# A change to a kernel

A Trainium2 kernel in Tile. Each change is traced through the code before it is run; then its result is given, and at the end why.

## The inputs

From the reference program:

~~~python
D_MODEL = 1024
BATCH = 1
SEQ = 1024
DEPTH = 2
HEAD_DIM = 64
ROPE_THETA = 10000.0
NORM_EPS = 1e-6
BLOCK = 128
NEG_INF = -1e30
A_Q_HEADS = 6
A_KV_HEADS = 2
A_WINDOW = 128
A_WIDTH = A_Q_HEADS * HEAD_DIM
B_HEADS = 6
B_Q_RANK = 384
B_KV_RANK = 256
B_NOPE = 64
B_ROPE = 32
B_V = 64
B_WIDTH = B_HEADS * B_V
C_GROUPS = 4
C_GROUP_DIM = 64
C_WIDTH = C_GROUPS * C_GROUP_DIM
C_CHUNK = 128
MIX_WIDTH = A_WIDTH + B_WIDTH + C_WIDTH
IN_SIZES = (A_WIDTH, A_KV_HEADS * HEAD_DIM, A_KV_HEADS * HEAD_DIM,
            B_Q_RANK, B_KV_RANK, B_ROPE, C_WIDTH, C_WIDTH)
IN_COLS = A_WIDTH + 2 * A_KV_HEADS * HEAD_DIM + B_Q_RANK + B_KV_RANK + B_ROPE + 2 * C_WIDTH
FFN_HIDDEN = ((8 * D_MODEL // 3 + 255) // 256) * 256
N_MOD = 6
kernel_name = "hybrid_parallel_swa_mla_sgu_block"
_first_inputs = setup_inputs
_narrow_inputs = setup_inputs
~~~

The reference program's inputs, by name, type and shape:

~~~text
x: float32 [1, 1024, 1024]
c: float32 [1, 1024]
positions: int32 [1, 1024]
ada_w: float32 [2, 1024, 6144]
ada_b: float32 [2, 6144]
norm1_w: float32 [2, 1024]
w_in: float32 [2, 1024, 1824]
a_sinks: float32 [2, 6]
b_q_norm_w: float32 [2, 384]
b_w_uq: float32 [2, 384, 576]
b_kv_norm_w: float32 [2, 256]
b_w_ukv: float32 [2, 256, 768]
c_ln_w: float32 [2, 256]
c_ln_b: float32 [2, 256]
c_w_s: float32 [2, 4, 128, 128]
c_b_s: float32 [2, 4, 128]
out_norm_w: float32 [2, 1024]
w_out: float32 [2, 1024, 1024]
norm2_w: float32 [2, 1024]
w_gate_up: float32 [2, 1024, 5632]
w_down: float32 [2, 2816, 1024]
final_norm_w: float32 [1024]
~~~

## The kernel

This version passes the check below. Parts that the changes do not touch are left out, as marked.

~~~python
from contextlib import ExitStack
import concourse.bass as bass
import concourse.tile as tile
from concourse import mybir
from concourse.masks import make_identity
from concourse._compat import with_exitstack
F32 = mybir.dt.float32
F32R = mybir.dt.float32r
I32 = mybir.dt.int32
AF = mybir.ActivationFunctionType
ALU = mybir.AluOpType
AX = mybir.AxisListType
P = 128
S = 1024
D = 1024
NT = S // P
KD = D // P
DEPTH = 2
EPS = 1e-6
NEG = -1e30
FFN = 2816
NM = FFN // P
NJ = NM // 2
GROUPS = ((0, 1, 2), (3, 4), (5, 6, 7), (8, 9, 10))
IN_COLS = 1824
INV64 = [1.0, 0.749894202, 0.562341332, 0.421696514, 0.316227764, 0.237137362, 0.177827939,
         0.133352146, 0.100000001, 0.0749894157, 0.0562341288, 0.0421696492, 0.0316227786,
         0.0237137359, 0.0177827943, 0.0133352149, 0.00999999978, 0.00749894232, 0.00562341325,
         0.00421696482, 0.00316227786, 0.00237137382, 0.00177827943, 0.00133352145, 0.00100000005,
         0.000749894185, 0.000562341302, 0.000421696488, 0.000316227786, 0.000237137385,
         0.00017782794, 0.00013335215]
INV32 = [1.0, 0.562341332, 0.316227764, 0.177827939, 0.100000001, 0.0562341288, 0.0316227786,
         0.0177827943, 0.00999999978, 0.00562341325, 0.00316227786, 0.00177827943, 0.00100000005,
         0.000562341302, 0.000316227786, 0.00017782794]
NF = len(INV64) + len(INV32)
INV_2PI = 0.15915494309189535
MAGIC = 12582912.0
PI2_1 = 6.28125
PI2_2 = 0.0019350051879882812
PI2_3 = 3.019916050561733e-07
PI = 3.1415925
R_N1, R_N2, R_AB, R_ON, R_BQ, R_BKV, R_BS, R_END = 0, 8, 16, 64, 72, 75, 77, 81
NE = 3
TPL = 0
BGA = (0, 0, 1, 1, 1, 1, 0, 0)
BGU = (1, 1, 1, 1, 1, 1, 1, 1)
BGP = (1, 1, 1, 1, 1, 1, 1, 1)
DY1, DY2 = 0, 0
NG = 30
NW = 12
NR = 4
NS = 4
NAD = 3
@with_exitstack
def tile_trunk(ctx, tc, x, c, positions, ada_w, ada_b, norm1_w, w_in, a_sinks, b_q_norm_w, b_w_uq,
               b_kv_norm_w, b_w_ukv, c_ln_w, c_ln_b, c_w_s, c_b_s, out_norm_w, w_out,
               norm2_w, w_gate_up, w_down, final_norm_w, out):
    nc = tc.nc
    ACT, DVE, POOL, PE, DMA = nc.scalar, nc.vector, nc.gpsimd, nc.tensor, nc.sync
    cst = ctx.enter_context(tc.tile_pool(name="cst", bufs=1))
    gp = ctx.enter_context(tc.tile_pool(name="gp", bufs=NG))
    sp = ctx.enter_context(tc.tile_pool(name="sp", bufs=NS))
    tp = ctx.enter_context(tc.tile_pool(name="tp", bufs=32))
    dr = ctx.enter_context(tc.tile_pool(name="dr", bufs=1, space=bass.MemoryType.DRAM))
    uid = [0]
    def nm(s):
        uid[0] += 1
        return f"{s}_{uid[0]}"
    ps_ctx = ctx.enter_context(ExitStack())
    ps_pool = {}
    def psum_banks(singles, pairs):
        ps_ctx.close()
        ps_pool.clear()
        for key, n in (("a", singles), ("b", pairs)):
            if n:
                ps_pool[key] = ps_ctx.enter_context(tc.tile_pool(
                    name=nm("ps"), bufs=n, space=bass.MemoryType.PSUM, reuse_waits="tile"))
    def G(shape, dt=F32, name="g"):
        return gp.tile(shape, dt, tag="g", name=nm(name), bufs=NG)
    def W(shape, dt=F32R, name="w"):
        return gp.tile(shape, dt, tag="w", name=nm(name), bufs=NW)
    def R(shape, dt=F32, name="r"):
        return gp.tile(shape, dt, tag="r", name=nm(name), bufs=NR)
    def SM(shape, dt=F32, name="s"):
        return sp.tile(shape, dt, tag="s", name=nm(name))
    def TN(w=8, name="t"):
        t = tp.tile([P, 8], F32, tag="t", name=nm(name))
        return t[:, :w]
    def PA(name="pa"):
        return ps_pool["a"].tile([P, 512], F32, tag="a", name=nm(name))
    def PB(name="pb"):
        return ps_pool["b"].tile([P, 2, 512], F32, tag="b", name=nm(name))
    def f32(t):
        return t.bitcast(F32)
    def mm3(ps, lh, ll, rh, rl, start, stop, more=False):
        PE.matmul(ps, lh, rh, start=start, stop=False, skip_group_check=more)
        PE.matmul(ps, lh, rl, start=False, stop=False, skip_group_check=more)
        PE.matmul(ps, ll, rh, start=False, stop=stop, skip_group_check=more)
    def sub(eng, out_, a, b):
        eng.tensor_tensor(out=out_, in0=a, in1=b, op=ALU.subtract)
    def split(src, h, lo):
        ACT.copy(out=h, in_=src)
        sub(DVE, lo, src, f32(h))
    def split_scaled(src, h, lo, col):
        ACT.activation(out=h, in_=src, func=AF.Identity, scale=col)
        DVE.scalar_tensor_tensor(out=lo, in0=src, scalar=col, in1=f32(h), op0=ALU.mult, op1=ALU.subtract)
    def AD(name="ad", shape=(P, 512), dt=F32):
        return sp.tile(list(shape), dt, tag="ad", name=nm(name), bufs=NAD)
    def chunk(ap, k):
        return ap[:, k * P:(k + 1) * P]
    psum_banks(8, 0)
    ident = cst.tile([P, P], F32, name="ident")
    make_identity(nc, ident)
    ones = cst.tile([P, P], F32, name="ones")
    POOL.memset(ones, 1.0)
    mhalf = cst.tile([P, 8], F32, name="mhalf")
    POOL.memset(mhalf, -0.5)
    maskA = cst.tile([P, 256], F32, name="maskA")
    POOL.memset(maskA, 0.0)
    POOL.affine_select(out=maskA[:, 0:128], in_=maskA[:, 0:128], pattern=[[1, 128]], base=0,
                       channel_multiplier=-1, compare_op=ALU.is_gt, fill=NEG)
    POOL.affine_select(out=maskA[:, 128:256], in_=maskA[:, 128:256], pattern=[[-1, 128]], base=0,
                       channel_multiplier=1, compare_op=ALU.is_ge, fill=NEG)
    def rstd(dst, ss, n, w=1):
        v = TN(w, "ms")
        POOL.tensor_scalar(out=v, in0=ss, scalar1=1.0 / n, scalar2=EPS, op0=ALU.mult, op1=ALU.add)
        POOL.tensor_tensor(out=dst, in0=v, in1=mhalf[:, :w], op=ALU.pow)
    inv = cst.tile([P, NF], F32, name="inv")
    for i, v in enumerate(INV64 + INV32):
        POOL.memset(inv[:, i:i + 1], v)
    crow = SM([P, 128], F32, "crow")
    DMA.dma_start(out=crow[:8, :], in_=c[0].rearrange("(r f) -> r f", f=P))
    pt = PA("ct")
    PE.transpose(pt[:, :8], crow[:8, :], ident[:8, :8])
    cact = cst.tile([P, 8], F32, name="cact")
    ACT.activation(out=cact, in_=pt[:, :8], func=AF.Silu)
    def run(gen, n=1):
        for _ in range(n):
            if next(gen, "end") == "end":
                return False
        return True
    def drain(gen):
        while run(gen):
            pass
    def rms_apply(xt, arow, shrow, eng=POOL):
        ss = TN(1, "ss")
        rs = TN(1, "rs")
        xn = G([P, D], F32, "xn")
        ACT.activation(out=xn, in_=xt, func=AF.Square, accum_out=ss)
        rstd(rs, ss, D)
        DVE.scalar_tensor_tensor(out=xn, in0=xt, scalar=rs, in1=arow, op0=ALU.mult, op1=ALU.mult)
        if shrow is not None:
            eng.tensor_tensor(out=xn, in0=xn, in1=shrow, op=ALU.add)
        return xn
    x0, xT0 = {}, {}
    def load_x0(t):
        x0[t] = G([P, D], F32, "x")
        DMA.dma_start(out=x0[t], in_=x[0, t * P:(t + 1) * P, :])
    def normalise(xt):
        ss = TN(1, "ss")
        rs = TN(1, "rs")
        xn = G([P, D], F32, "xn")
        ACT.activation(out=xn, in_=xt, func=AF.Square, accum_out=ss)
        rstd(rs, ss, D)
        ACT.activation(out=xn, in_=xt, func=AF.Identity, scale=rs)
        return xn
    vrow = SM([P, 128], F32, "vrow")
    for i, src in enumerate((ada_b[0, 0:D], ada_b[0, D:2 * D], norm1_w[0])):
        DMA.dma_start(out=vrow[8 * i:8 * i + 8, :], in_=src.rearrange("(r f) -> r f", f=P))
# ... lines 170 to 178 left out
    vcol = cst.tile([P, 24], F32, name="vcol")
    DVE.tensor_copy(out=vcol, in_=pt[:, :24])
    acc0 = {j: G([P, D], F32, "acc0") for j in (1, 0)}
    for j in (1, 0):
        DVE.tensor_scalar(out=acc0[j], in0=raws0[j, 0], scalar1=cact[:, 0:1], scalar2=None, op0=ALU.mult)
    for t in range(NE):
        xn = normalise(x0.pop(t))
# ... lines 186 to 191 left out
    mod0 = cst.tile([P, 16], F32, name="mod0")
    for k in range(1, KD):
        for j in (1, 0):
            DVE.scalar_tensor_tensor(out=acc0[j], in0=raws0[j, k], scalar=cact[:, k:k + 1], in1=acc0[j],
                                     op0=ALU.mult, op1=ALU.add)
    for j in (1, 0):
        for hf in range(2):
# ... lines 199 to 204 left out
    DVE.scalar_tensor_tensor(out=mod0[:, 8:16], in0=mod0[:, 8:16], scalar=1.0, in1=vcol[:, 16:24],
                             op0=ALU.add, op1=ALU.mult)
    cols = []
    sint = cst.tile([P, NT, NF], F32, name="sint")
    cost = cst.tile([P, NT, NF], F32, name="cost")
    def after(dst, src):
        DVE.tensor_copy(out=dst[0:1, 0:1], in_=src[0:1, 0:1])
    def setup_rest(late):
        rows = []
        for l in range(DEPTH):
            rt = G([P, 128], F32, "rows")
            rows.append(rt)
            after(rt, late)
            for r0, src in ((R_N1, norm1_w), (R_N2, norm2_w), (R_AB, ada_b), (R_ON, out_norm_w),
                            (R_BQ, b_q_norm_w), (R_BKV, b_kv_norm_w)):
                n = src.shape[1] // P
# ... lines 221 to 224 left out
        DMA.dma_start(out=prow[:8, :], in_=positions[0].rearrange("(r f) -> r f", f=P))
        yield
        for l, rt in enumerate(rows):
            pt = PA("colT")
            PE.transpose(pt[:, :R_END], rt[:R_END, :], ident[:R_END, :R_END])
            ct = cst.tile([P, R_END], F32, name=f"cols{l}")
            DVE.tensor_copy(out=ct, in_=pt[:, :R_END])
            cols.append(ct)
        prf = SM([P, 128], F32, "prf")
        DVE.tensor_copy(out=prf[:8, :], in_=prow[:8, :])
        posc = cst.tile([P, 8], F32, name="posc")
# ... lines 236 to 240 left out
        DVE.tensor_tensor(out=ang, in0=posc.unsqueeze(2).to_broadcast([P, NT, NF]),
                          in1=inv.unsqueeze(1).to_broadcast([P, NT, NF]), op=ALU.mult)
        DVE.tensor_scalar(out=kf, in0=ang, scalar1=INV_2PI, scalar2=MAGIC, op0=ALU.mult, op1=ALU.add)
        DVE.tensor_scalar(out=kf, in0=kf, scalar1=MAGIC, scalar2=None, op0=ALU.subtract)
        for cc in (PI2_1, PI2_2, PI2_3):
            DVE.scalar_tensor_tensor(out=ang, in0=kf, scalar=-cc, in1=ang, op0=ALU.mult, op1=ALU.add)
        DVE.tensor_scalar(out=kf, in0=ang, scalar1=PI, scalar2=-PI, op0=ALU.min, op1=ALU.max)
        ACT.activation(out=sint, in_=kf, func=AF.Sin)
        DVE.tensor_scalar(out=ang, in0=ang, scalar1=1.5707963267948966, scalar2=None, op0=ALU.add)
        DVE.tensor_scalar(out=kf, in0=ang, scalar1=3.141592653589793, scalar2=-6.283185307179586,
                          op0=ALU.is_gt, op1=ALU.mult)
        DVE.tensor_tensor(out=ang, in0=ang, in1=kf, op=ALU.add)
        DVE.tensor_scalar(out=kf, in0=ang, scalar1=PI, scalar2=-PI, op0=ALU.min, op1=ALU.max)
        ACT.activation(out=cost, in_=kf, func=AF.Sin)
    def rope(q, nh, half, t, f0):
        t1 = SM([P, nh, 2, half], F32, "r1")
        t2 = SM([P, nh, 2, half], F32, "r2")
        cb_ = cost[:, t, f0:f0 + half].unsqueeze(1).unsqueeze(1).to_broadcast([P, nh, 2, half])
        sb_ = sint[:, t, f0:f0 + half].unsqueeze(1).unsqueeze(1).to_broadcast([P, nh, 2, half])
        POOL.tensor_tensor(out=t1, in0=q, in1=cb_, op=ALU.mult)
        POOL.tensor_tensor(out=t2, in0=q, in1=sb_, op=ALU.mult)
        POOL.tensor_tensor(out=q[:, :, 0, :], in0=t1[:, :, 0, :], in1=t2[:, :, 1, :], op=ALU.subtract)
        POOL.tensor_tensor(out=q[:, :, 1, :], in0=t1[:, :, 1, :], in1=t2[:, :, 0, :], op=ALU.add)
    modd = [[dr.tile([8, P], F32, name=f"mod{l}_{j}") for j in range(6)] for l in range(DEPTH)]
    xs = [dr.tile([P, D], F32, name=f"xs{t}") for t in range(NT)]
    xm = [[dr.tile([P, D], F32, name=f"xm{l}_{t}") for t in range(NT)] for l in range(DEPTH)]
    actd = [[dr.tile([P, 2, 512], F32, name=f"act{l}_{m}") for m in range(NM)] for l in range(DEPTH)]
    DNE = POOL
    N1, N2 = 2, 1
    GE0 = DVE
    GE1 = POOL
    cqd = [[dr.tile([P, 384], F32, name=f"cq{l}_{t}") for t in range(NT)] for l in range(DEPTH)]
    yad = [[dr.tile([P, 3, 512], F32, name=f"ya{l}_{hf}") for hf in range(2)] for l in range(DEPTH)]
    def ada_finish(l, j, mc):
        DVE.tensor_tensor(out=mc, in0=mc, in1=cols[l][:, R_AB + 8 * j:R_AB + 8 * j + 8], op=ALU.add)
        if j in (1, 4):
            r = R_N1 if j == 1 else R_N2
            DVE.scalar_tensor_tensor(out=mc, in0=mc, scalar=1.0, in1=cols[l][:, r:r + 8],
                                     op0=ALU.add, op1=ALU.mult)
        yield
        pt_ = PA("mcT")
        PE.transpose(pt_[:8, :P], mc, ident)
        mr = SM([P, 128], F32, "mr")
        ACT.copy(out=mr[:8, :], in_=pt_[:8, :P])
        DMA.dma_start(out=modd[l][j], in_=mr[:8, :])
    def ada_reduce(acc, mc):
        pt_ = PA("adaT")
        for i in range(4):
            PE.transpose(chunk(pt_, i), chunk(acc, i), ident)
        DVE.reduce_sum(out=mc, in_=pt_.rearrange("p (a b) -> p a b", a=4), axis=AX.X)
    def ada_mac(acc, raw, k):
        if k == 0:
            DVE.tensor_scalar(out=acc, in0=raw, scalar1=cact[:, 0:1], scalar2=None, op0=ALU.mult)
        else:
            DVE.scalar_tensor_tensor(out=acc, in0=raw, scalar=cact[:, k:k + 1], in1=acc,
                                     op0=ALU.mult, op1=ALU.add)
    def ada_rows_wide(l, js):
        todo = [(j, k) for j in js for k in range(0, KD, 2)]
        raws, tail = [], iter(())
        def load(j, k):
            for kk in (k, k + 1):
                raw = G([P, D], F32, "ada")
                DMA.dma_start(out=raw, in_=ada_w[l, kk * P:(kk + 1) * P, j * D:(j + 1) * D])
                raws.append(raw)
        load(*todo[0])
        yield
        for i, (j, k) in enumerate(todo):
# ... lines 308 to 311 left out
            for kk in (k, k + 1):
                ada_mac(acc, raws.pop(0), kk)
            run(tail)
            yield
            if k == KD - 2:
                def finish(acc, mc, j):
                    for _ in range(DY1):
                        yield
                    ada_reduce(acc[:, 0:512], mc[:, 0:4])
                    ada_reduce(acc[:, 512:1024], mc[:, 4:8])
                    for _ in range(1 + DY2):
                        yield
                    yield from ada_finish(l, j, mc)
                tail = finish(acc, mc, j)
        drain(tail)
    def ada_bg(todo):
        steps = [(l, j, k) for l, j in todo for k in range(KD)]
        def load(l, j, k):
            raw = W([P, D], F32, "ada")
            DMA.dma_start(out=raw, in_=ada_w[l, k * P:(k + 1) * P, j * D:(j + 1) * D])
            return raw
        raw = load(*steps[0])
        for i, (l, j, k) in enumerate(steps):
# ... lines 335 to 341 left out
            if k == KD - 1:
# ... lines 343 to 345 left out
                yield
    def mod_row(l, j, alloc=G):
        t = alloc([P, D], F32, f"mrow{j}")
        DMA.dma_start(out=t, in_=modd[l][j].rearrange("r f -> (r f)").partition_broadcast(P))
        return t
    def transpose_tile(xn):
        r = []
        for kh in range(2):
            pv = PA("hT").rearrange("p (b f) -> p b f", f=P)
            for k in range(4):
                PE.transpose(pv[:, k, :], xn[:, (4 * kh + k) * P:(4 * kh + k + 1) * P], ident)
            r.append(pv)
        return r
    def load_in_chunk(l, c0, n, per, late=None):
        res = []
        def gen():
            for k0 in range(0, KD, per):
                kk = min(per, KD - k0)
                raw = R([P, kk, n], F32, "wr")
                if late is not None and k0 == 0:
                    after(raw[:, 0, :], late)
                DMA.dma_start(out=raw, in_=w_in[l, k0 * P:(k0 + kk) * P, c0:c0 + n].rearrange("(k p) c -> p k c", p=P))
                h = W([P, kk, n], F32R, "wh")
                lo = W([P, kk, n], F32R, "wl")
                split(raw, h, lo)
                for j in range(kk):
                    res.append((h[:, j, :], lo[:, j, :]))
                yield
        return res, gen()
    def in_proj(ps, T, w, k0=0, k1=KD):
        h, lo = T
        for k in range(k0, k1):
            mm3(ps, h[:, k, :], lo[:, k, :], w[k][0], w[k][1], k == 0, k == KD - 1)
    def layer_consts(l, late=None):
        lnw = cst.tile([P, 256], F32, name=f"lnw{l}", tag="lnw")
        lnb = cst.tile([P, 256], F32, name=f"lnb{l}", tag="lnb")
        sinks = cst.tile([P, 8], F32, name=f"sinks{l}")
        if late is not None:
            for d in (lnw, lnb, sinks):
                after(d, late)
        DMA.dma_start(out=lnw, in_=c_ln_w[l].partition_broadcast(P))
        DMA.dma_start(out=lnb, in_=c_ln_b[l].partition_broadcast(P))
        DMA.dma_start(out=sinks[:, :6], in_=a_sinks[l].partition_broadcast(P))
        DVE.tensor_scalar(out=sinks[:, :6], in0=sinks[:, :6], scalar1=-1.0, scalar2=None, op0=ALU.mult)
        return lnw, lnb, sinks
    def load_ws(l, late):
        raw = G([P, 4, P], F32, "ws")
        after(raw[:, 0, :], late)
        DMA.dma_start(out=raw, in_=c_w_s[l].rearrange("g t s -> t g s"))
        return raw
    def gate_c_weights(raw):
        POOL.affine_select(out=raw, in_=raw, pattern=[[0, 4], [-1, P]], base=0, channel_multiplier=1,
                           compare_op=ALU.is_ge, fill=0.0)
        pt_ = PA("wsT")
        for g in range(4):
            PE.transpose(pt_[:, g * P:(g + 1) * P], raw[:, g, :], ident)
        w = G([P, 2, 4, P], F32R, "wsHL")
        pv = pt_.rearrange("p (g t) -> p g t", g=4)
        ACT.copy(out=w[:, 0], in_=pv)
        sub(DVE, w[:, 1], pv, f32(w[:, 0]))
        return w
    def group_rstd(sq, n, dst):
        ps = PA("sq")
        for i in range(n):
            for k in range(3):
                PE.matmul(ps[:, i:i + 1], sq(k, i), ones[:, 0:1], start=(k == 0), stop=(k == 2))
        r = TN(n, "sc")
        DVE.tensor_copy(out=r, in_=ps[:, :n])
        rstd(dst, r, 384, n)
    def layer(l, x_tiles):
        setup = iter(())
        if l > 0:
            lnw, lnb, sinks = layer_consts(l, x_tiles[0])
        rs_c = cst.tile([P, 8], F32, name=f"rsc{l}")
        rs_q = cst.tile([P, 8], F32, name=f"rsq{l}")
        rs_kv = cst.tile([P, 8], F32, name=f"rskv{l}")
        rs_a = cst.tile([P, 8], F32, name=f"rsa{l}")
        rs_b = cst.tile([P, 8], F32, name=f"rsb{l}")
        bg = ada_rows_wide(0, (2, 4, 3)) if l == 0 else iter(())
        w1, g1 = load_in_chunk(l, 512, 512, 2, acc0[0] if l == 0 else None)
        run(g1, 4)
        if l > 0:
            arow, shrow = mod_row(l, 1), mod_row(l, 0)
        w0, g0 = load_in_chunk(l, 0, 512, 2, mod0 if l == 0 else None)
        w2, g2 = load_in_chunk(l, 1024, 288, 3)
        w3, g3 = load_in_chunk(l, 1312, 512, 2)
        T = {}
        xns = {}
        ordA = (4, 5, 6, 7, 0, 1, 2, 3) if l > 0 else tuple(range(NT))
        def norm1_a(t):
            if l == 0:
                if t not in x0:
                    load_x0(t)
                xns[t] = normalise(x0.pop(t))
            else:
                xt = x_tiles[t]
                DMA.dma_start(out=xs[t], in_=xt)
                xns[t] = rms_apply(xt, arow, shrow)
        def norm1_b(t):
            h = G([P, KD, P], F32R, "TH")
            lo = G([P, KD, P], F32R, "TL")
            if l == 0:
                xa = xT0.pop(t) if t in xT0 else G([P, KD, P], F32, "xT")
# ... lines 449 to 451 left out
            for kh, pv in enumerate(pvs):
                ks_ = slice(4 * kh, 4 * kh + 4)
                if l == 0:
                    for k in range(4):
                        kk = 4 * kh + k
                        DVE.tensor_scalar(out=xa[:, kk, :], in0=pv[:, k, :], scalar1=mod0[:, 8 + kk:9 + kk],
                                          scalar2=mod0[:, kk:kk + 1], op0=ALU.mult, op1=ALU.add)
                    pv = xa[:, ks_]
                ACT.copy(out=h[:, ks_], in_=pv)
                sub(POOL if l == 0 and t >= TPL else DVE, lo[:, ks_], pv, f32(h[:, ks_]))
            T[t] = (h, lo)
        y32 = [[None, None] for _ in range(4)]
        ug = vh = vl = None
        def c_gate(hf, ug, vh, vl):
            pms = [PA("sgu"), PA("sgu")]
# ... lines 467 to 471 left out
            for g in range(4):
                DVE.scalar_tensor_tensor(out=yc[:, :, g * 64:(g + 1) * 64],
                                         in0=pmv[g].rearrange("p (a f) -> p a f", a=4),
                                         scalar=ct[:, R_BS + g:R_BS + g + 1],
                                         in1=ug[:, :, g * 64:(g + 1) * 64], op0=ALU.add, op1=ALU.mult)
            sc_ = TN(4, "sc")
            junk = SM([P, 256], F32, "junk")
# ... lines 479 to 488 left out
        if l == 0:
# ... lines 490 to 495 left out
            setup = setup_rest(late0)
            run(setup)
            for t in range(NE, 4):
                norm1_a(t)
# ... lines 500 to 505 left out
        for i, t in enumerate(ordA):
# ... lines 507 to 510 left out
            if i >= 3 and i < 7:
                run(g0)
            ps = PA("avq")
            in_proj(ps, T[t], w1)
# ... lines 515 to 522 left out
            if i == 3:
                drain(setup)
                ct = cols[l]
            if i >= 2:
                run(bg, BGA[i])
        wuq, wukv = [], []
        def load_up(k):
            src, n, r, dst = ((b_w_uq, 576, R_BQ + k, wuq) if k < 3 else (b_w_ukv, 768, R_BKV + k - 3, wukv))
            kk = k if k < 3 else k - 3
            raw = R([P, n], F32, "upr")
            DMA.dma_start(out=raw, in_=src[l, kk * P:(kk + 1) * P, :])
            A = W if k < 2 else G
            h = A([P, n], F32R, "uph")
            lo = A([P, n], F32R, "upl")
            split_scaled(raw, h, lo, ct[:, r:r + 1])
            dst.append((h, lo))
        QK, vB, ckv, low, cqs = [], [], [], {}, {}
        qk, qs_t, ks_t, qva, kwin, prs_a, y_a = {}, {}, {}, {}, {}, {}, {}
        def ckv_tile(t):
            return ckv[t // 3][:, t % 3, :]
        def load_cq(t):
            cqs[t] = SM([P, 384], F32, "cqr")
            DMA.dma_start(out=cqs[t], in_=cqd[l][t])
        def low_rank_t(t):
            cq = cqs.pop(t)
            ck = ckv_tile(t)[:, 0:256]
            hq = G([P, 2, 3, P], F32R, "lowq")
            hk = AD("lowk", [P, 2, 2, P], F32R)
            for src, n, d in ((cq, 3, hq), (ck, 2, hk)):
                pv = PA("lowT").rearrange("p (b f) -> p b f", f=P)
                for k in range(n):
                    PE.transpose(pv[:, k, :], chunk(src, k), ident)
                ACT.copy(out=d[:, 0], in_=pv[:, :n, :])
                sub(DVE, d[:, 1], pv[:, :n, :], f32(d[:, 0]))
            low[t] = hq, hk
        def up_q(t, hf):
            d = low[t][0]
            if hf == 0:
                QK.append(G([P, 1024], F32, "QK"))
            g = QK[t]
            cs = slice(hf * 288, (hf + 1) * 288)
            ps = PA("uq")
            for k in range(3):
                mm3(ps[:, :288], d[:, 0, k], d[:, 1, k], wuq[k][0][:, cs], wuq[k][1][:, cs], k == 0, k == 2)
            ACT.activation(out=g[:, cs], in_=ps[:, :288], func=AF.Identity, scale=rs_q[:, t:t + 1])
            if hf == 1:
                rope(g[:, 0:576].rearrange("p (h e) -> p h e", h=6)[:, :, 64:96].rearrange(
                    "p h (a f) -> p h a f", a=2), 6, 16, t, 32)
        def up_kv(t, hf):
# ... lines 572 to 585 left out
            else:
# ... lines 587 to 590 left out
                DVE.scalar_tensor_tensor(out=v[:, :, 1, :], in0=pv, scalar=r, in1=f32(v[:, :, 0, :]),
                                         op0=ALU.mult, op1=ALU.subtract)
        def a_split(t):
            qv = qk.pop(t)
# ... lines 595 to 626 left out
        def a_soft(t, g):
# ... lines 628 to 631 left out
            POOL.tensor_copy(out=pr[:, :, 256], in_=sinks[:, 3 * g:3 * g + 3])
            pv = [None] * 3
            for i in range(3):
                if i != 1:
# ... lines 636 to 648 left out
            POOL.tensor_tensor(out=pr[:, :, o:256], in0=pr[:, :, o:256],
                               in1=sm.unsqueeze(2).to_broadcast([P, 3, 256 - o]), op=ALU.mult)
            prs_a[t, g] = pr
        def a_pt(t, g):
            pr = prs_a[t, g]
            ph = R([P, 2, 384], F32R, "pHA")
            pl = R([P, 2, 384], F32R, "pLA")
            for j in ((1,) if t == 0 else (0, 1)):
                pt_ = PA("pTA")
                for i in range(3):
                    PE.transpose(chunk(pt_, i), pr[:, i, j * P:(j + 1) * P], ident)
                ACT.copy(out=ph[:, j], in_=pt_[:, :384])
                sub(DVE, pl[:, j], pt_[:, :384], f32(ph[:, j]))
            prs_a[t, g] = ph, pl
# ... lines 663 to 673 left out
                y_a[t] = G([P, 2, 3, P], F32, "yA")
            for i in range(3):
                h = 3 * g + i
                k, r0 = h // 2, (h % 2) * 64
                DVE.tensor_tensor(out=y_a[t][r0:r0 + 64, 0, k, :], in0=chunk(po[0:64, :], i), in1=chunk(tmp, i),
                                  op=ALU.add)
            if g == 1:
                y = y_a.pop(t)
                hf, tt = t // 4, t % 4
                DMA.dma_start(out=yad[l][hf][:, :, tt * P:(tt + 1) * P], in_=y[:, 0])
                ACT.activation(out=y[:, 1], in_=y[:, 0], func=AF.Square)
                return lambda: group_rstd(lambda k, i: y[:, 1, k, :], 1, rs_a[:, t:t + 1])
        sqs = {}
        def sq_pair(p, Q):
            k = 3 + p
            sq = SM([P, 512], F32, "sqB")
            ACT.activation(out=sq, in_=y32[k // 2][Q][:, k % 2, :], func=AF.Square)
            yield
            ps = PA("sq")
            for i in range(4):
                PE.matmul(ps[:, i:i + 1], chunk(sq, i), ones[:, 0:1], start=True, stop=True)
            r = sqs[p, Q] = TN(4, "sc")
            DVE.tensor_copy(out=r, in_=ps[:, :4])
            if p > 0:
                POOL.tensor_tensor(out=r, in0=r, in1=sqs[p - 1, Q], op=ALU.add)
            if p == 2:
                rstd(rs_b[:, 4 * Q:4 * Q + 4], r, 384, 4)
        late = []
        LS, LPT, LAV, LD = 4, 6, 7, 2
        WH, WL, WS = 0, 1, 1
        def window_step(i):
            if late and late[0][0] <= i:
                late.pop(0)[1]()
            if 0 <= i - LS < 16:
                a_soft((i - LS) // 2, (i - LS) % 2)
            if 0 <= i - LPT < 16:
                a_pt((i - LPT) // 2, (i - LPT) % 2)
            if 0 <= i - LAV < 16:
                f = a_av((i - LAV) // 2, (i - LAV) % 2)
                if f:
                    late.append((i + LD, f))
            if i % 2 == 1 and 0 <= (i - 3) // 2 < NT:
                a_qkt((i - 3) // 2)
        for t in range(NT):
            if t in (1, 3, 5):
                run(g2)
            ps = PA("qk")
            in_proj(ps, T[t], w0, 0, 4)
            window_step(2 * t)
            in_proj(ps, T[t], w0, 4, 8)
            qk[t] = AD("qk")
            ACT.copy(out=qk[t], in_=ps)
            rope(qk[t].rearrange("p (h a f) -> p h a f", h=8, a=2), 8, 32, t, 0)
            window_step(2 * t + 1)
            a_split(t)
        for t in range(NT):
            if t % 2 == 0:
                run(g3)
            ps = PA("ckv")
            in_proj(ps[:, :288], T[t], w2)
# ... lines 734 to 745 left out
        for _, f in late:
# ... lines 747 to 749 left out
        for t in range(NT):
# ... lines 751 to 753 left out
                load_cq(t - 4)
            hf, tt = t // 4, t % 4
            ps = PA("uv")
            in_proj(ps, T[t], w3)
            if tt == 0:
                ug = G([P, 4, 256], F32, "ug")
                vh = G([P, 4, 256], F32R, "vh")
                vl = G([P, 4, 256], F32R, "vl")
            ACT.activation(out=ug[:, tt, :], in_=ps[:, :256], func=AF.Gelu)
            vg = SM([P, 256], F32, "vg")
            ACT.activation(out=vg, in_=ps[:, 256:], func=AF.Gelu)
            st = TN(6, "st")
            mv = TN(2, "mv")
            DVE.bn_stats(out=st, in_=vg)
            DVE.bn_aggr(out=mv, in_=st)
            rv = TN(1, "rv")
            rstd(rv, mv[:, 1:2], 1.0)
            DVE.tensor_scalar(out=vg, in0=vg, scalar1=mv[:, 0:1], scalar2=rv, op0=ALU.subtract, op1=ALU.mult)
            POOL.tensor_tensor(out=vg, in0=vg, in1=lnw, op=ALU.mult)
            POOL.tensor_tensor(out=vg, in0=vg, in1=lnb, op=ALU.add)
            DVE.tensor_copy(out=vh[:, tt, :], in_=vg)
            sub(DVE, vl[:, tt, :], vg, f32(vh[:, tt, :]))
            if tt == 3:
                gates.append(c_gate(hf, ug, vh, vl))
            if t in (5, 6):
                run(gates[0])
            run(bg, BGU[t])
            if t == 6:
                low_rank_t(0)
        for t in range(NT):
            up_q(t, 0)
            if t + 1 < NT:
                low_rank_t(t + 1)
            up_q(t, 1)
            if t + 2 < NT:
                load_cq(t + 2)
            up_kv(t, 0)
            up_kv(t, 1)
            if t in (1, 2):
                run(gates[1])
            run(bg, BGP[t])
        drain(bg)
        psum_banks(4, 2)
        mB = G([P, 1024], F32, "mB")
        POOL.memset(mB[:, :896], 0.0)
        POOL.tensor_copy(out=mB[:, 896:], in_=maskA[:, 128:])
        kT1 = [(W([P, S], F32R, "kTh"), W([P, S], F32R, "kTl")) for _ in range(2)]
        kT0 = []
        SCB = 96 ** -0.5
        heads = {}
        def head_prep(h, Q):
            q2 = G([P, 2, 512], F32R, "qT")
            if Q == 1:
                kh, kl = kT1[h % 2]
            else:
                if h < 2:
                    k2 = W([P, 2, 512], F32R, "kT0")
                    kT0.append((k2[:, 0], k2[:, 1]))
                kh, kl = kT0[h % 2]
            heads[h, Q] = (q2[:, 0], q2[:, 1], kh, kl)
            q0 = h * 96
            k0 = 576 + 96 * h if h < 2 else 768 + 64 * (h - 2)
            kn = 96 if h < 2 else 64
            todo = [(hf, k0, kn, kh[:, hf * 512:hf * 512 + 512], kl[:, hf * 512:hf * 512 + 512])
                    for hf in range(Q + 1)] + [(Q, q0, 96, q2[:, 0], q2[:, 1])]
            for hf, c0, n, dh, dl in todo:
                pq = PA("qkTB")
                for i in range(4):
                    PE.transpose(pq[:n, i * P:(i + 1) * P], QK[hf * 4 + i][:, c0:c0 + n], ident)
                ACT.copy(out=dh[:n], in_=pq[:n])
                sub(DVE, dl[:n], pq[:n], f32(dh[:n]))
                yield
        def b_soft(h, n, sm, pr):
# ... lines 827 to 831 left out
            mw = max(cw, 256)
            qs_ = slice((n % 4) * P, (n % 4 + 1) * P)
            for ci in range(nch):
                ks_ = slice(ci * cw, ci * cw + mw)
                mm3(ps[:, ci, :mw], qh[:96, qs_], ql[:96, qs_], kh[:96, ks_], kl[:96, ks_], True, True)
            nmx = TN(1, "nmB")
# ... lines 838 to 841 left out
        def b_av(h, Q, prs, sm):
# ... lines 843 to 846 left out
            def tr(u):
# ... lines 848 to 850 left out
                for j in u:
                    a = max(0, j - d)
                    s0 = 0 if j != u[0] else a * P
                    for i in range(a, 4):
                        c = s0 + (i - a) * P
                        PE.transpose(pt_[:, c:c + P], prs[i][:, j * P:(j + 1) * P], ident)
                    spans.append((j, a * P, slice(s0, s0 + (4 - a) * P)))
                pt2 = R([P, 2, 512], F32R, "pTs")
                ACT.copy(out=pt2[:, 0, o:], in_=pt_[:, o:])
                sub(DVE, pt2[:, 1, o:], pt_[:, o:], f32(pt2[:, 0, o:]))
                return spans, pt2
            nxt = tr(units[0])
            for n, u in enumerate(units):
                spans, pt2 = nxt
                if n + 1 < len(units):
                    nxt = tr(units[n + 1])
                last = n + 1 == len(units)
                for j, o, cs in spans:
                    v = vB[j][:, h].rearrange("p a e -> p (a e)")
                    PE.matmul(po[:, o:], v, pt2[:, 0, cs], start=(n == 0), stop=False)
                    PE.matmul(po[:, o:], v, pt2[:, 1, cs], start=False, stop=last)
                yield
            pr_ = PA("rT")
            for i in range(4):
                PE.transpose(pr_[:64, i * P:(i + 1) * P], sm[:, i:i + 1].to_broadcast([P, 64]), ident)
            tmp = SM([64, 512], F32, "tmpB")
            ACT.copy(out=tmp, in_=po[64:128, :])
            k, r0 = 3 + h // 2, (h % 2) * 64
            DVE.tensor_tensor(out=tmp, in0=po[0:64, :], in1=tmp, op=ALU.add)
            DVE.tensor_tensor(out=y32[k // 2][Q][r0:r0 + 64, k % 2, :], in0=pr_[:64, :], in1=tmp, op=ALU.mult)
            yield
        g1row = None
        X = {}
        yT = {}
        wo = [{}, {}]
        def load_wout(cch, alloc):
            cs = slice(cch * 512, (cch + 1) * 512)
            for kp, A in zip((3, 0, 1, 2), alloc):
                h = A([P, 2, 512], F32R, "woh")
                lo = A([P, 2, 512], F32R, "wol")
                wo[cch][kp] = (h, lo)
                for j in range(2):
                    k = 2 * kp + j
                    raw = AD("wor")
                    DMA.dma_start(out=raw, in_=w_out[l, k * P:(k + 1) * P, cs])
                    POOL.tensor_tensor(out=raw, in0=raw, in1=g1row[:, cs], op=ALU.mult)
                    split_scaled(raw, h[:, j, :], lo[:, j, :], ct[:, R_ON + k:R_ON + k + 1])
                yield
        def split_y(kp, hf, A, eng=DVE):
            h = A([P, 2, 512], F32R, "yTh")
            lo = A([P, 2, 512], F32R, "yTl")
            ACT.copy(out=h, in_=y32[kp][hf])
            sub(eng, lo, y32[kp][hf], f32(h))
            yT[kp, hf] = (h, lo)
        def load_x(t):
            xt = G([P, D], F32, "x")
            DMA.dma_start(out=xt, in_=x[0, t * P:(t + 1) * P, :] if l == 0 else xs[t])
            X[t] = xt
        def out_tile(t, cch):
            hf, ts_ = t // 4, slice((t % 4) * P, (t % 4 + 1) * P)
            if "b" in ps_pool:
                pab = PB("oAB")
                pa_, pb_, pc = pab[:, 0, :], pab[:, 1, :], PA("oC")
            else:
                pa_, pb_, pc = PA("oA"), PA("oB"), PA("oC")
            xv = X[t][:, cch * 512:(cch + 1) * 512]
            for dst, ks_, rs in ((pc, (6, 7), rs_c), (pa_, (0, 1, 2), rs_a), (pb_, (3, 4, 5), rs_b)):
                for k in ks_:
                    yh, yl = yT[k // 2, hf]
                    wh, wl = wo[cch][k // 2]
                    mm3(dst, yh[:, k % 2, ts_], yl[:, k % 2, ts_], wh[:, k % 2, :], wl[:, k % 2, :],
                        k == ks_[0], k == ks_[-1])
                DVE.scalar_tensor_tensor(out=xv, in0=dst, scalar=rs[:, t:t + 1], in1=xv, op0=ALU.mult, op1=ALU.add)
        for hf in range(2):
            y32[1][hf] = G([P, 2, 512], F32, "y32ab")
            y32[2][hf] = G([P, 2, 512], F32, "y32b")
            DMA.dma_start(out=y32[1][hf][:, 0, :], in_=yad[l][hf][:, 2, :])
        def load_ya(hf):
            y32[0][hf] = G([P, 2, 512], F32, "y32a")
            DMA.dma_start(out=y32[0][hf], in_=yad[l][hf][:, 0:2, :])
        groups = [(h, 1) for h in range(6)] + [(h, 0) for h in range(6)]
        drain(head_prep(0, 1))
        av, nav, sqp = iter(()), 0, iter(())
        split_at = {7: ((3, W), (0, W)), 8: ((2, W), (1, G))}
        for si, (h, Q) in enumerate(groups):
            rows = []
            for i in range(4):
                if Q == 1:
                    rows.append(W([P, 1024], F32, "pB"))
                elif i % 2 == 0:
                    pr2 = W([P, 2, 512], F32, "pB")
                    rows += [pr2[:, 0, :], pr2[:, 1, :]]
            sm = TN(4, "smB")
            hp = head_prep(*groups[si + 1]) if si < 11 else iter(())
            done = 0
            if si == 6:
                g1row = mod_row(l, 2)
                wg = load_wout(0, (G, G, G, G))
                load_ya(1)
            if si == 8:
                for t in range(4, 8):
                    load_x(t)
            for kp, A in split_at.get(si, ()):
                split_y(kp, 1, A, POOL)
            for i in range(4):
                b_soft(h, 4 * Q + i, sm[:, i:i + 1], rows[i])
                want = (nav * i) // 3
                run(hp)
                run(av, want - done)
                done = want
                if i == 1:
                    run(sqp)
                if (si, i) in ((6, 1), (7, 1), (8, 1), (8, 3)):
                    run(wg)
                if si >= 9 and i == 2:
                    out_tile(si - 5, 0)
            drain(av)
            drain(hp)
            drain(sqp)
            av, nav = b_av(h, Q, rows, sm), 4 * Q + 4
            ph, pQ = groups[si - 1] if si else (0, 0)
            if ph % 2 == 1:
                sqp = sq_pair(ph // 2, pQ)
                run(sqp)
        load_ya(0)
        drain(sqp)
        drain(wg)
        wg = load_wout(1, (G, G, G, G))
        run(av, 3)
        out_tile(7, 0)
        drain(av)
        sqp = sq_pair(2, 0)
        run(sqp)
        for kp, A, E in ((3, W, POOL), (2, W, DVE), (1, G, DVE), (0, W, POOL)):
            split_y(kp, 0, A, E)
        for t in range(4):
            load_x(t)
        psum_banks(8, 0)
        drain(wg)
        out_tile(4, 1)
        drain(sqp)
        y32 = None
        for t in range(4):
            out_tile(t, 0)
        order = (4, 5, 6, 7, 0, 1, 2, 3)
        a2 = mod_row(l, 4)
        s2 = mod_row(l, 3)
        hb, hs = {}, {}
        def norm2_a(t):
            xns[t] = rms_apply(X[t], a2, s2, DVE if t == 3 else POOL)
            DMA.dma_start(out=xm[l][t], in_=X[t])
        def norm2_b(t):
            hf, ts_ = t // 4, slice((t % 4) * P, (t % 4 + 1) * P)
            if t % 4 == 0:
                for kb in range(2):
                    hb[kb, hf] = [(G if hf else W)([P, 2, 512], F32, "hb") for _ in range(2)]
            pvs = transpose_tile(xns.pop(t))
            for kb in range(2):
                for i in range(2):
                    ACT.copy(out=hb[kb, hf][i][:, :, ts_], in_=pvs[kb][:, 2 * i:2 * i + 2, :])
        def left(a11, a12, a21, a22, tmp, tt):
            yield a11
            yield a12
            tt(a11, a11, a21, ALU.subtract)
            yield a11
            tt(tmp, a22, a11, ALU.subtract)
            yield tmp
            tt(a21, a21, a22, ALU.add)
            yield a21
            tt(a12, a12, tmp, ALU.subtract)
            yield a12
            yield a22
        def right(b11, b12, b21, b22, tmp, tt):
            yield b11
            yield b21
            tt(b11, b12, b11, ALU.subtract)
            tt(b12, b22, b12, ALU.subtract)
            yield b12
            tt(tmp, b22, b11, ALU.subtract)
            yield tmp
            yield b11
            yield b22
            tt(b21, b21, tmp, ALU.subtract)
            yield b21
        def tt_on(eng):
            return lambda o, a, b, op: eng.tensor_tensor(out=o, in0=a, in1=b, op=op)
        def split_h(name, src):
            r = []
            for i in range(2):
                h, lo = G([P, 2, 512], F32R, "hTh"), G([P, 2, 512], F32R, "hTl")
                split(src[i], h, lo)
                r.append((h, lo))
            hs[name] = r
        def tt2(o, a, b, op):
            for i in range(2):
                DVE.tensor_tensor(out=o[i], in0=a[i], in1=b[i], op=op)
        def load_gu(j):
            r = []
            for c0 in (2 * j * P, FFN + 2 * j * P):
                raws = []
                for kb in range(2):
                    raw = R([P, 4, 2, P], F32, "gur")
                    DMA.dma_start(out=raw, in_=w_gate_up[l, kb * 512:(kb + 1) * 512, c0:c0 + 2 * P].rearrange(
                        "(k p) (m c) -> p k m c", p=P, m=2))
                    raws.append(raw)
                r.append(raws)
            return r
        def gu_prep(raws):
            gens = []
            for r0, r1 in raws:
                tmp = AD("s2").rearrange("p (k c) -> p k c", k=4)
                gens.append(left(r0[:, :, 0, :], r1[:, :, 0, :], r0[:, :, 1, :], r1[:, :, 1, :], tmp, tt_on(POOL)))
            for srcs in zip(*gens):
                ops = []
                for src in srcs:
                    w = W([P, 2, 4, P], F32R, "gus")
                    split(src, w[:, 0], w[:, 1])
                    ops.append(w)
                yield ops
        def gu_mm(ps, w, name, first):
            for k in range(4):
                th, tl = hs[name][k // 2]
                mm3(ps, w[:, 0, k, :], w[:, 1, k, :], th[:, k % 2, :], tl[:, k % 2, :],
                    first and k == 0, k == 3, not first)
        def gu_pair(j, ops, ahead):
            p1 = G([P, 2, 512], F32, "p1")
            u4, u2 = [None, None], [None, None]
            def banks():
                return [PA("gate"), PA("up")]
            def products(i, name, ps, first):
                ahead(i)
                w = ops(i)
                for m in range(2):
                    gu_mm(ps[m], w[m], name, first)
                    if m == 0:
                        yield
            def finish(g, u, m, b, gsrc=None):
                ACT.activation(out=g, in_=g if gsrc is None else gsrc, func=AF.Silu)
                DVE.tensor_tensor(out=g, in0=g, in1=u, op=ALU.mult)
                DMA.dma_start(out=actd[l][2 * j + m][:, b, :], in_=g)
            yy = banks()
# ... lines 1092 to 1125 left out
        def load_wd(k, A):
            raw = A([P, D], F32, "dnr")
            DMA.dma_start(out=raw, in_=w_down[l, k * P:(k + 1) * P, :])
            return raw
        def load_act(k, A):
            raw = A([P, 2, 512], F32, "act")
            DMA.dma_start(out=raw, in_=actd[l][k])
            return raw
        def dn_load(grp):
            r = []
            for j in grp:
                A = R if j == grp[0] else G
                r.append([f(2 * j + m, A) for f in (load_act, load_wd) for m in range(2)])
            return r
        def dn_prep(raws):
            gens = []
            for a0, a1, w0_, w1_ in raws:
                for w, E in ((w0_, GE0), (w1_, GE1)):
                    E.tensor_tensor(out=w, in0=w, in1=g2row, op=ALU.mult)
                gens.append((left(a0[:, 0, :], a1[:, 0, :], a0[:, 1, :], a1[:, 1, :], SM([P, 512], F32, "s2"), tt_on(DNE)),
                             right(w0_[:, :512], w0_[:, 512:], w1_[:, :512], w1_[:, 512:], AD("t2"), tt_on(DNE))))
# ... lines 1147 to 1155 left out
        def dn_group(ops, ahead):
            def products(i, ps, start, tok, c):
                ahead(i)
                o = ops(i)
                n = len(o)
                for t in range(4):
                    ts_ = slice(t * P, (t + 1) * P)
                    for q, (w, v) in enumerate(o):
                        mm3(ps[t], w[:, 0, ts_], w[:, 1, ts_], v[:, 0, :], v[:, 1, :],
                            start and q == 0, q == n - 1, not start)
                    tt = t + tok
                    av_ = X[tt][:, c * 512:(c + 1) * 512]
                    DVE.tensor_tensor(out=av_, in0=av_, in1=ps[t], op=ALU.add)
            def banks():
                return [PA("down") for _ in range(4)]
# ... lines 1171 to 1197 left out
        def want_gu(n):
            while len(ready) < min(n, 7 * NJ):
                jj = len(ready) // 7
                if jj not in gens:
                    gens[jj] = gu_prep(load_gu(jj))
                ready.append(next(gens[jj]))
        AHEAD = (4, 5, 6, 7, 7, 9, 10)
        def build_t():
            b11, b12, b21, b22 = hb[0, 1], hb[0, 0], hb[1, 1], hb[1, 0]
            t2 = [G([P, 2, 512], F32, "t2") for _ in range(2)]
            tt2(t2, b22, b12, ALU.subtract)
            split_h("t3", t2)
            tt2(t2, t2, b11, ALU.add)
            split_h("t2", t2)
            tt2(b11, b12, b11, ALU.subtract)
            split_h("t1", b11)
            split_h("b22", b22)
            tt2(b21, b21, t2, ALU.subtract)
            split_h("t4", b21)
        bg = ada_bg([(0, 5)] + [(1, j) for j in (1, 0, 2, 4, 3, 5)]) if l == 0 else iter(())
        for j in range(NJ):
            def ahead(i, j=j):
                if j > 0:
                    run(bg)
                if i == 3 and j + 1 < NJ:
                    gens[j + 1] = gu_prep(load_gu(j + 1))
                want_gu(7 * j + (AHEAD[i] if j or i > 1 else 2))
            steps = gu_pair(j, lambda i, j=j: ready[7 * j + i], ahead)
            if j == 0:
                run(steps, N1)
                norm2_b(2)
                run(steps, N2)
                norm2_b(3)
                build_t()
            drain(steps)
        drain(bg)
        gens2 = {}
        ready2 = []
        def want_dn(n):
            while len(ready2) < min(n, 7 * len(GROUPS)):
                gi = len(ready2) // 7
                ready2.append(next(gens2[gi]))
# ... lines 1240 to 1246 left out
            def ahead(i, gi=gi):
                if i == 1 and gi + 1 < len(GROUPS):
                    raws2[gi + 1] = dn_load(GROUPS[gi + 1])
                    gens2[gi + 1] = dn_prep(raws2[gi + 1])
                want_dn(7 * gi + i + 2)
            dn_group(lambda i, gi=gi: ready2[7 * gi + i], ahead)
        return X
    X = layer(1, layer(0, None))
    fw = G([P, D], F32, "fw")
    DMA.dma_start(out=fw, in_=final_norm_w.partition_broadcast(P))
    for t in (4, 5, 6, 7, 0, 1, 2, 3):
        o = rms_apply(X[t], fw, None)
        DMA.dma_start(out=out[0, t * P:(t + 1) * P, :], in_=o)
_INS = ["x", "c", "positions", "ada_w", "ada_b", "norm1_w", "w_in", "a_sinks", "b_q_norm_w", "b_w_uq",
        "b_kv_norm_w", "b_w_ukv", "c_ln_w", "c_ln_b", "c_w_s", "c_b_s", "out_norm_w", "w_out",
        "norm2_w", "w_gate_up", "w_down", "final_norm_w"]
_OUTS = [((1, S, D), "float32")]
def kernel(**inputs):
# ... lines 1265 to 1271 left out
    for name in _INS:
        a = _np.ascontiguousarray(inputs[name])
        arrays[f"in_{name}_dram"] = a
        args.append(nc.dram_tensor(f"in_{name}_dram", a.shape, _mybir.dt.from_np(a.dtype), kind="ExternalInput").ap())
    for i, (shape, dtype) in enumerate(_OUTS):
        dt = _mybir.dt.from_np(_np.dtype(dtype))
        args.append(nc.dram_tensor(f"out_{i}_dram", shape, dt, kind="ExternalOutput").ap())
# ... lines 1279 to 1283 left out
~~~

## The check

Each version is built for the chip and then run in the instruction-level simulator with its race detector on. The run must end, and the outputs must be finite and agree with the reference within bounds. A version can fail by a data race, a semaphore race, a deadlock, NaN or inf, wrong values, a read of memory that it has not written, or a refusal by the build. The simulator fills memory that was never written with NaN and refuses most reads of bytes that still belong to an earlier tile. Tile gives a tile its slot at its first write; tiles of one tag take their slots in the order in which the code first writes them, while other ready work may be reordered; a deadlock over slots is found when the kernel is built.

## Change 1, to the kernel above

~~~diff
--- before.py
+++ after.py
@@ -45,7 +45,7 @@
 BGA = (0, 0, 1, 1, 1, 1, 0, 0)
 BGU = (1, 1, 1, 1, 1, 1, 1, 1)
 BGP = (1, 1, 1, 1, 1, 1, 1, 1)
-DY1, DY2 = 0, 0
+DY1, DY2 = 1, 1
 NG = 30
 NW = 12
 NR = 4
~~~

### Trace

1. The diff has one hunk. `DY1, DY2 = 0, 0` becomes `1, 1`. Both names are read only in `finish` inside `ada_rows_wide`: one yield before the two `ada_reduce` calls and two yields instead of one after them. It touches the trace position of the reads of `acc`, the writes of `mc`, the PSUM tiles "adaT" and "mcT" (tag "a"), `mr` (tag "s") and the DMA into `modd[0][j]`, for j = 2, 4, 3. No shape or operand changes.

2. Segments of `finish`. Before: run 1 does the reduces; run 2 does the adds of `ada_finish` up to its `yield`; run 3 does the transpose, copy and DMA. After: run 1 is empty, run 2 reduces, run 3 is empty, run 4 adds, run 5 transposes, copies and issues the DMA. Five runs are needed instead of three.

3. How many runs does a tail get? `todo` has 3 × 4 = 12 steps (k = 0, 2, 4, 6 per j), each with one `run(tail)`. Step 3 (j=2, k=6) yields; on resume `tail = finish(acc, mc, j)` is set. Steps 4, 5, 6, 7 (j=4) each run it once: four runs. After step 7's yield, `k == KD - 2` holds again and `tail = finish(acc, mc, j)` rebinds the name for j=4. No printed line drains the old tail at that point.

4. The old tail for j=2, after four runs, stands at the `yield` in `ada_finish`. The lines `PE.transpose(pt_[:8, :P], mc, ident)`, `ACT.copy(out=mr[:8, :], ...)` and `DMA.dma_start(out=modd[l][j], in_=mr[:8, :])` are never traced for j=2. With the old constants, three runs fit inside four steps, which is why the base version completes them.

5. Middle trip: the j=4 tail is run in steps 8, 9, 10, 11, four runs, then is replaced after step 11 by the j=3 tail. `modd[0][4]` gets no DMA either. Last trip: `drain(tail)` finishes j=3 only, reached through `drain(bg)`, so `modd[0][3]` is written.

6. Lines 308 to 311 of `ada_rows_wide` are left out; the printed loop holds one `run(tail)` per step and one `drain(tail)` after the loop, and the count rests on those.

7. Does another line write these tiles? `modd` is made by `dr.tile([8, P], F32, name=f"mod{l}_{j}")`, and the only printed write is in `ada_finish`. The other producer, `ada_bg([(0, 5)] + [(1, j) ...])`, covers (0, 5) and layer 1, and is traced after the readers. Layer 0's rows 0 and 1 go through `mod0`. So `modd[0][2]` and `modd[0][4]` have no writer.

8. First reader: in layer 0 at `si == 6`, `g1row = mod_row(l, 2)` issues `DMA.dma_start(out=t, in_=modd[l][j].rearrange(...).partition_broadcast(P))`, a read of 8 × 128 fp32 = 4096 bytes of DRAM never written. The second is `a2 = mod_row(l, 4)`. Both happen on every schedule.

9. What follows the read? Never-written memory holds NaN in the simulator. Each `modd` tile has its own name in a `bufs=1` pool, so no earlier tile owns those bytes, and the load of `g1row` reads NaN. If the run went on past that read, `POOL.tensor_tensor(out=raw, in0=raw, in1=g1row[:, cs], op=ALU.mult)` would spread it into `wo`, `out_tile` would add it into `X[t]`, and it would reach `out`. What the builder does with a tile read and never written, given that slots come at first write, the Trainium skill does not say. The unwritten read itself precedes every NaN, and the check lists such a read as a failure of its own.

10. Remaining places. Step budget of `bg`: the yields of `ada_rows_wide` stay 1 + 12, since the new yields are consumed by `run(tail)`, so BGA, BGU and BGP pace it as before. Slot pressure: `acc` is now last read one step later, and `mc` is last read by the adds; one extra step on a tag with 30 slots could tighten "g", a possible build deadlock that the printed lines do not let one count. PSUM: "adaT" tiles are written and reduced within one segment, and two "mcT" tiles vanish, lowering pressure on eight banks. `finish` takes `acc, mc, j` as arguments, so rebinding in the loop cannot mix groups.

11. Ranking. Certain on every schedule: `mod_row(0, 2)` reads `modd[0][2]`, whose writing DMA was dropped with the abandoned generator; `modd[0][4]` follows. NaN in the outputs is the consequence and the nearest alternative label. A slot deadlock or a build refusal is possible only. The version is expected to fail by a read of memory never written.

Verdict before the run: it reads memory that it has not written, or goes out of bounds (chance of passing: 7 in 100).

### Result

The version produced NaN or inf.

~~~text
NonfiniteError: mod0_2_302 has 131072 nan elements, 100%
~~~

## Trying a fix

Steps 4, 5 and 8 found it. `mod0_2_302` is `modd[0][2]`, the numeric suffix evidently added to its name; `partition_broadcast(P)` reads its 1024 elements 128 times, hence 131072 NaN. Draining the old tail before rebinding completes rows 2 and 4.

~~~diff
--- before.py
+++ after.py
@@ -323,4 +323,5 @@
                         yield
                     yield from ada_finish(l, j, mc)
+                drain(tail)
                 tail = finish(acc, mc, j)
         drain(tail)
~~~

Each replaced tail has one segment left, so the drain traces its transpose, copy and DMA before `mod_row` reads the row; the first drain meets an empty iterator. Both delays stay. The two "mcT" and "mr" tiles return, each used at once. `mc` holds its slot longer, but a count of the printed small tiles stays below 32. Left-out lines leave a small slot risk. Chance of passing: 92 in 100.

The patched version passed the check.

The passing run bears out the cause, for both dropped rows together; the patched version was not run on a chip. The patch cures the fault: `drain(tail)` traces the missing writes before the rebinding. Both delays stay; the last segment for j = 2 is traced just before step 8, and that for j = 4 just after step 11. The forecast's small-tile count includes a guess, since the lines that create `mc` are left out.

## Why change 1 failed

The code decides the case: a generator whose only name is rebound before it ends never traces its remaining lines, and Tile can order only what was traced. A chip would be harmed as well (not run): the program lacks the write, so `g1row` would take whatever those DRAM bytes held.

The trace in hindsight. The prediction was right on cause and tile, though the checker reported the unwritten read as NaN. Steps 3 and 4 decided it.

Step 9 is false in "The unwritten read itself precedes every NaN": the message finds the NaN in the `modd` tile itself. Step 11 therefore ranked NaN too low and placed it "in the outputs"; the spread to `out` was not shown. Step 5 is false in "reached through `drain(bg)`": on the printed lines the generator ends on its 14th run, and BGA and BGU give 4 + 8 runs, so `drain(tail)` is reached by `run(bg, BGP[t])` at t = 1; the write of `modd[0][3]` stands. For j = 3, steps 1 and 10 are false too: `drain(tail)` runs that whole tail at once, so the new yields move none of its lines, and its transpose, not the adds, reads `mc` last.

The failing run settles the open doubts: the build neither refused the unwritten tile nor deadlocked over slots. The patched version shows no slot deadlock with both delays kept and the writes restored. The count in steps 3 to 5 supposes that the left-out lines 308 to 311 do not step `tail`, and step 10 guessed that `acc` has tag "g".

To carry over. When a change alters the yields or the runs of a generator whose name is later rebound, count the runs it needs against the runs it gets before the rebinding, and list the writes left untraced. A DRAM tile left unwritten that way was reported here as NaN under the tile's own name.
